# A change to a kernel

A Trainium2 kernel in Tile for eight cores. Each change is traced through the code before it is run; then its result is given, and at the end why.

## The inputs

From the reference program:

~~~python
D_MODEL = 1024
BATCH = 1
SEQ = 256
DEPTH = 2
N_MIXERS = 4
D_FF = 2816
BLOCK = 128
LN_EPS = 1e-5
RMS_EPS = 1e-6
NEG = -1e30
SWA_HEADS = 16
SWA_KV_HEADS = 4
SWA_HEAD_DIM = 64
SWA_WINDOW = 128
MLA_HEADS = 16
MLA_Q_LORA = 768
MLA_KV_LORA = 256
MLA_NOPE = 64
MLA_ROPE = 32
MLA_V = 64
ROPE_THETA = 10000.0
DSA_HEADS = 16
DSA_KV_HEADS = 4
DSA_HEAD_DIM = 64
IDX_HEADS = 8
IDX_DIM = 64
IDX_TOPK = 256
SB_HEADS = 16
SB_HEAD_DIM = 64
ALPHA = (2.0 * DEPTH) ** 0.25
BETA = (8.0 * DEPTH) ** -0.25
kernel_name = "interleaved_hybrid_swa_mla_dsa_stickbreak_macaron"
_drawn_inputs = setup_float32
def setup_float32(seed: int = 0) -> dict:
    key = jax.random.key(0)
    ks = iter(jax.random.split(key, 32))
    def dense(shape, fan_in, scale=1.0):
        return jax.random.normal(next(ks), shape, jnp.float32) * (scale * fan_in ** -0.5)
    def gain(shape):
        return 1.0 + 0.02 * jax.random.normal(next(ks), shape, jnp.float32)
    nA, nB, nC, nD = (_n_layers_of(m) for m in range(N_MIXERS))
    D = D_MODEL
    a_in = (SWA_HEADS + 2 * SWA_KV_HEADS) * SWA_HEAD_DIM
    b_in = MLA_Q_LORA + MLA_KV_LORA + MLA_ROPE
    c_in = (DSA_HEADS + 2 * DSA_KV_HEADS) * DSA_HEAD_DIM + IDX_HEADS * IDX_DIM + IDX_DIM + IDX_HEADS
    d_in = 3 * SB_HEADS * SB_HEAD_DIM
    return {
        "x": jax.random.normal(next(ks), (BATCH, SEQ, D), jnp.float32),
        "ffn1_w_gu": dense((DEPTH, D, 2 * D_FF), D),
        "ffn1_w_down": dense((DEPTH, D_FF, D), D_FF, BETA),
        "ffn2_w_gu": dense((DEPTH, D, 2 * D_FF), D),
        "ffn2_w_down": dense((DEPTH, D_FF, D), D_FF, BETA),
        "ln_g": gain((DEPTH, 3, D)),
        "ln_b": 0.02 * jax.random.normal(next(ks), (DEPTH, 3, D), jnp.float32),
        "a_w_in": dense((nA, D, a_in), D),
        "a_sinks": jax.random.normal(next(ks), (nA, SWA_HEADS), jnp.float32),
        "a_w_o": dense((nA, SWA_HEADS * SWA_HEAD_DIM, D), SWA_HEADS * SWA_HEAD_DIM, BETA),
        "b_w_in": dense((nB, D, b_in), D),
        "b_q_norm": gain((nB, MLA_Q_LORA)),
        "b_w_uq": dense((nB, MLA_Q_LORA, MLA_HEADS * (MLA_NOPE + MLA_ROPE)), MLA_Q_LORA),
        "b_kv_norm": gain((nB, MLA_KV_LORA)),
        "b_w_ukv": dense((nB, MLA_KV_LORA, MLA_HEADS * (MLA_NOPE + MLA_V)), MLA_KV_LORA),
        "b_w_o": dense((nB, MLA_HEADS * MLA_V, D), MLA_HEADS * MLA_V, BETA),
        "c_w_in": dense((nC, D, c_in), D),
        "c_w_o": dense((nC, DSA_HEADS * DSA_HEAD_DIM, D), DSA_HEADS * DSA_HEAD_DIM, BETA),
        "d_w_in": dense((nD, D, d_in), D),
        "d_w_o": dense((nD, SB_HEADS * SB_HEAD_DIM, D), SB_HEADS * SB_HEAD_DIM, BETA),
    }
def setup_float32(seed=0):
    import zlib
    import numpy as np
    out = dict(_drawn_inputs(seed))
    spreads = {}
    factors = {'a_sinks': 4.178, 'b_q_norm': 8.0, 'b_kv_norm': 8.0}
    for name, (base, spread) in spreads.items():
        noise = np.random.default_rng([zlib.crc32(name.encode()), seed]).standard_normal(out[name].shape)
        drawn = base * np.exp(spread * noise) if base else spread * noise
        out[name] = __import__('jax').numpy.asarray(drawn.astype(out[name].dtype))
    for name, factor in factors.items():
        out[name] = (out[name] * factor).astype(out[name].dtype)
    return out
def setup_inputs():
    return {k: jnp.asarray(v).astype(jnp.bfloat16) for k, v in setup_float32(0).items()}
~~~

## The kernel

This version passes the check below.

~~~python
import numpy as np
import concourse.bass as bass
from concourse import mybir
BF = mybir.dt.bfloat16
F32 = mybir.dt.float32
I32 = mybir.dt.int32
ALU = mybir.AluOpType
ACT = mybir.ActivationFunctionType
CORES = ("core_a", "core_b", "hbm")
ALPHA = (2.0 * 2) ** 0.25
LN_EPS = 1e-5
RMS_EPS = 1e-6
NEG = -1e30
FS = 352
KT = 8
def input_shard_spec():
    return {
        "ffn1_w_down": (None, CORES, None),
        "ffn2_w_down": (None, CORES, None),
        "a_sinks": (None, CORES),
        "a_w_o": (None, CORES, None),
        "b_w_uq": (None, None, CORES),
        "b_w_ukv": (None, None, CORES),
        "b_w_o": (None, CORES, None),
    }
def _tables():
    f = np.float32
    import ml_dtypes
    b16 = ml_dtypes.bfloat16
    slopes = np.array([2.0 ** (-8.0 * (i + 1) / 16) for i in range(16)], f)
    qi = np.arange(128)[:, None]
    kj = np.arange(256)[None, :]
    dist = qi + 128 - kj
    ok = (dist >= 0) & (dist < 128)
    bias = np.where(ok[None], -slopes[:, None, None] * dist[None].astype(f), f(NEG)).astype(f)
    bias = bias.reshape(8, 2, 128, 256).transpose(0, 2, 1, 3).copy()
    causal = np.where(dist >= 0, f(0), f(NEG)).astype(f)
    sel = np.zeros((8, 128, 16), f)
    for r in range(8):
        sel[r, 16 * r + np.arange(16), np.arange(16)] = 1
    mask = np.zeros((128, 2, 16), f)
    for p in range(128):
        mask[p, 0, p % 16] = 0.25
        mask[p, 1, p % 16] = 1.0
    bfc = np.concatenate([np.eye(128, dtype=f), mask.reshape(128, 32), np.zeros((128, 128), f)], 1)
    for i in range(32):
        bfc[i, 160 + 64 + i] = 1
        bfc[i, 160 + 96 + i] = 1
        bfc[32 + i, 160 + 64 + i] = 1
        bfc[32 + i, 160 + 96 + i] = 1
    pos = np.arange(256, dtype=f)
    inv = (10000.0 ** (-np.arange(0, 32, 2, dtype=f) / f(32))).astype(f)
    ang = pos[:, None] * inv[None]
    cos, sin = np.cos(ang).astype(f), np.sin(ang).astype(f)
    sc = f(96.0 ** -0.5)
    cs = np.full((128, 256), sc, f)
    cs[64:80] = cs[80:96] = cos.T * sc
    cs[96:112] = -sin.T * sc
    cs[112:128] = sin.T * sc
    kr = np.zeros((8, 32, 2, 2, 16), f)
    for r in range(8):
        for h in range(2):
            t = 128 * h + 16 * r + np.arange(16)
            kr[r, 0:16, 0, h] = kr[r, 16:32, 0, h] = cos[t].T
            kr[r, 0:16, 1, h] = -sin[t].T
            kr[r, 16:32, 1, h] = sin[t].T
    fc = np.concatenate([cs, causal], 1)
    return dict(bias=bias.reshape(8 * 128, 512), sel=sel.reshape(8 * 128, 16).astype(b16), bfc=bfc.astype(b16),
                fc=fc, kr=kr.reshape(8 * 32, 64))
def kernel(tc, ins, outs):
    nc = tc.nc
    out = outs[0]
    G = [list(range(8))]
    T = {k: nc.inline_tensor(v, name="tab_" + k) for k, v in _tables().items()}
    pid = nc.sync.partition_id()
    from contextlib import ExitStack
    with ExitStack() as es:
        wp = es.enter_context(tc.sbuf_pool(name="wts", bufs=1))
        ex = es.enter_context(tc.sbuf_pool(name="exch", bufs=1))
        wk = es.enter_context(tc.sbuf_pool(name="work", bufs=2))
        ps = es.enter_context(tc.psum_pool(name="ps", bufs=1))
        def pst(shape, tag, bufs, dt=F32):
            return ps.tile(shape, dt, tag=tag, name=tag, bufs=bufs)
        def wt(shape, name, dt=BF):
            return wp.tile(shape, dt, name=name)
        xs = wt([128, 2, 1024], "xs")
        bfc = wt([128, 288], "bfc")
        ident = bfc[:, 0:128]
        mask = [bfc[:, 128:144], bfc[:, 144:160]]
        emap = bfc[0:64, 160:288]
        selt = wt([128, 16], "selt")
        vecs = wt([104, 128], "vecs")
        gu = [wt([128, KT, 2, FS], f"gu{i}") for i in range(4)]
        dn = [wt([128, 3, 1024], f"dn{i}") for i in range(4)]
        aq = wt([128, KT, 128], "aq")
        ak = wt([128, KT, 2, 64], "ak")
        av = wt([128, KT, 64], "av")
        awo = wt([128, 1024], "awo")
        biasA = wt([128, 2, 256], "biasA", F32)
        sinkb = wt([128, 2], "sinkb")
        fc = wt([128, 512], "fc", F32)
        cs, causal = fc[:, 0:256], fc[:, 256:512]
        krt = wt([32, 2, 2, 16], "krt", F32)
        bw = wt([128, KT, 1088], "bw")
        uqs = wt([128, 6, 192], "uqs")
        ukvs = wt([128, 2, 256], "ukvs")
        bwo = wt([128, 1024], "bwo")
        gate = [None]
        def ld(o, i, eng=None):
            d = (eng or nc.sync).dma_start(out=o, in_=i)
            if gate[0] is not None:
                tc.add_manual_dep(d.ins, gate[0].ins.name, mybir.DependencyInfo(mybir.DependencyClass.Sync, mybir.DependencyReason.DATA), reason="paced load")
        def kp(ap):
            return ap.rearrange("(k p) f -> p k f", p=128)
        def gu_piece(i, c, n):
            l, src = i // 2, ins[("ffn1", "ffn2")[i % 2] + "_w_gu"]
            st = KT // n
            for g in range(2):
                ld(gu[i][:, c * st:(c + 1) * st, g, :], kp(src[l, c * st * 128:(c + 1) * st * 128, bass.ds(pid * FS + g * 8 * FS, FS)]))
        def dn_piece(i, m):
            l, src = i // 2, ins[("ffn1", "ffn2")[i % 2] + "_w_down"]
            M = 128 if m < 2 else 96
            ld(dn[i][0:M, m, :], src[l, 128 * m:128 * m + M, :])
        def L(f, *a):
            return lambda: f(*a)
        kvh = nc.sync.snap(pid // 2)
        aw = ins["a_w_in"]
        loads = {
            "aq": lambda: ld(aq[:], kp(aw[0, :, bass.ds(pid * 128, 128)])),
            "ak": lambda: ld(ak[:, :, 0, :], kp(aw[0, :, bass.ds(kvh * 64 + 1024, 64)])),
            "av": lambda: ld(av[:], kp(aw[0, :, bass.ds(kvh * 64 + 1280, 64)])),
            "awo": lambda: ld(awo[:], ins["a_w_o"][0, :, :]),
            "bias": lambda: ld(biasA[:].rearrange("p h k -> p (h k)"), T["bias"][bass.ds(pid * 128, 128), :]),
            "fc": lambda: ld(fc[:], T["fc"][:, :]),
            "krt": lambda: ld(krt[:].rearrange("p a b c -> p (a b c)"), T["kr"][bass.ds(pid * 32, 32), :]),
            "uq": lambda: ld(uqs[:], kp(ins["b_w_uq"][0, :, :])),
            "ukv": lambda: ld(ukvs[:], kp(ins["b_w_ukv"][0, :, :])),
            "bwo": lambda: ld(bwo[:], ins["b_w_o"][0, :, :]),
        }
        for k in range(KT):
            loads[f"bw{k}"] = L(lambda k: ld(bw[:, k, 0:1056], ins["b_w_in"][0, 128 * k:128 * k + 128, :]), k)
        for i in range(4):
            for c in range(4):
                loads[f"gu{i}.{c}"] = L(gu_piece, i, c, 4)
            for m in range(3):
                loads[f"dn{i}.{m}"] = L(dn_piece, i, m)
        rx2 = [[ex.tile([128, 1024], BF, name=f"rx{s}_{h}") for h in range(2)] for s in range(2)]
        rx = [rx2[s % 2] for s in range(6)]
        agA = [[ex.tile([128, 8, 8, 16], BF, name=f"ag{s}_{h}") for h in range(2)] for s in range(2)]
        agM = [ex.tile([128, 8, 11, 16], BF, name=f"agm_{h}") for h in range(2)]
        ag = [agA[0], agA[1], agA[0], agM, agA[1]]
        fin = [ex.tile([128, 1024], BF, name=f"fin{h}") for h in range(2)]
        pay = []
        for h in range(2):
            p = ex.tile([128, 11, 16], BF, name=f"pay{h}")
            nc.gpsimd.memset(p[:], 0.0)
            pay.append(p)
        onesd = wt([128, 128], "onesd")
        nc.gpsimd.memset(onesd[:], 1.0 / 1024)
        warm = wt([128, 512], "warm")
        nc.vector.memset(warm[:], 0.0)
        ones = wt([128, 128], "ones")
        nc.gpsimd.memset(ones[:], 1.0)
        bva = wt([128, 48], "bva", F32)
        alltiles = [t[:] for row in [*rx2, *agA, agM, fin] for t in row]
        cc = es.enter_context(tc.collective(replica_groups=G, shared_outs=alltiles, sems=24))
        sem_i = [0]
        def send(dst, src, **pat):
            s = cc.sems[sem_i[0]]
            sem_i[0] += 1
            inc = cc.remote_dma_broadcast_einops(dst[:], src[:], remote_sem=s, **pat)
            cc.wait_inc(s, inc, acquire=[dst[:]])
        for h in range(2):
            ld(xs[:, h, :], ins["x"][0, 128 * h:128 * h + 128, :])
        ld(bfc[:], T["bfc"][:, :], nc.scalar)
        gu_piece(0, 0, 4)
        ld(selt[:], T["sel"][bass.ds(pid * 128, 128), :])
        for c in range(1, 4):
            gu_piece(0, c, 4)
        for m in range(3):
            dn_piece(0, m)
        vT = wt([128, 104], "vT", F32)
        nsink = wt([128, 2], "nsink", F32)
        uq = wt([128, 6, 2, 128], "uq")
        uqv = uqs[:].rearrange("p k (h f) -> p k h f", h=2)
        wkn = wt([128, 2, 2, 128], "wkn")
        ukv4 = ukvs[:].rearrange("p k (h f) -> p k h f", h=2)
        def load_vecs():
            for k, lo, n in (("ln_g", 0, 48), ("ln_b", 48, 48), ("b_q_norm", 96, 6), ("b_kv_norm", 102, 2)):
                v = ins[k][:, :, :] if n == 48 else ins[k][:, :]
                ld(vecs[lo:lo + n, :], v.flatten().rearrange("(a p) -> a p", p=128))
            ld(sinkb[:], ins["a_sinks"][0:1, :].broadcast_to([128, 2]))
        def prep_vecs():
            vps = pst([128, 104], "g", 4, BF)
            nc.tensor.transpose(vps[:], vecs[:], ident[0:104, 0:104])
            nc.scalar.copy(vT[:], vps[:])
            nc.gpsimd.tensor_scalar(bva[:], vT[:, 48:96], ALPHA, None, ALU.mult)
            nc.gpsimd.tensor_scalar(nsink[:], sinkb[:], -1.0, None, ALU.mult)
        def prep_swa():
            nc.gpsimd.tensor_copy(ak[:, :, 1, :], ak[:, :, 0, :])
        def prep_mla():
            nc.gpsimd.memset(wkn[:], 0.0)
            nc.gpsimd.tensor_copy(bw[:, :, 1056:1072], bw[:, :, 1040:1056])
            nc.gpsimd.tensor_copy(bw[:, :, 1072:1088], bw[:, :, 1024:1040])
            nc.gpsimd.tensor_copy(wkn[:, :, :, 0:64], ukv4[:, :, :, 0:64])
            nc.gpsimd.tensor_copy(uq[:, :, :, 96:112], uqv[:, :, :, 80:96])
            nc.gpsimd.tensor_copy(uq[:, :, :, 112:128], uqv[:, :, :, 64:80])
            nc.gpsimd.tensor_copy(uq[:, :, :, 0:96], uqv)
        res = [None, None]
        xT = [wt([128, KT, 128], f"xT{h}") for h in range(2)]
        def prologue(h):
            tp = [pst([128, 4, 128], "d", 2, BF) for _ in range(2)]
            for k in range(KT):
                nc.tensor.transpose(tp[k // 4][:, k % 4, :], xs[:, h, 128 * k:128 * k + 128], ident)
            nc.vector.tensor_copy(xT[h][:, 0:4, :], tp[0][:])
            nc.scalar.copy(xT[h][:, 4:8, :], tp[1][:])
        def own_residual(h):
            rp = pst([128, KT, 16], "y", 2)
            for k in range(KT):
                nc.tensor.matmul(rp[:, k, :], lhsT=xs[:, h, 128 * k:128 * k + 128], rhs=selt[:], start=True, stop=True)
            r = wk.tile([128, 2, KT, 16], BF, name=f"res{h}")
            nc.scalar.mul(r[:, 0], rp[:], ALPHA)
            nc.vector.scalar_tensor_tensor(r[:, 1], rp[:], ALPHA, r[:, 0], ALU.mult, ALU.subtract)
            res[h] = r
        first = [None]
        def mm(*a, **k):
            i = nc.tensor.matmul(*a, **k)
            if first[0] is None:
                first[0] = i
            return i
        def partial_out(s, h, pd):
            sb = wk.tile([128, 1024], BF, name=f"part{h}", bufs=1)
            nc.vector.tensor_copy(sb[:, 0:512], pd[0][:])
            nc.scalar.copy(sb[:, 512:1024], pd[1][:])
            send(rx[s][h], sb, rearrange="R (S a) f -> S (R a) f")
        MS = [128, 128, 96]
        def act_gate(g, m):
            M = MS[m]
            th = wk.tile([128, 128], F32, name="th", bufs=3)
            nc.scalar.activation(th[0:M, :], g, ACT.Tanh, scale=0.5)
            w = wk.tile([128, 128], F32, name="w", bufs=3)
            nc.vector.scalar_tensor_tensor(w[0:M, :], th[0:M, :], 1.0, g, ALU.add, ALU.mult)
            return w
        def act_up(w, u, m):
            ht = wk.tile([128, 128], BF, name="ht", bufs=6)
            nc.vector.tensor_tensor(ht[0:MS[m], :], w[0:MS[m], :], u, ALU.mult)
            return ht
        def ffn(i, s, h, x, k_outer=False):
            hts = []
            def wgu(k, e, m):
                return gu[i][:, k, e, 128 * m:128 * m + MS[m]]
            if k_outer:
                gs = [pst([128, 2, 128], "g", 4) for _ in range(3)]
                for k in range(KT):
                    for m in range(3):
                        for e in range(2):
                            mm(gs[m][0:MS[m], e, :], lhsT=wgu(k, e, m), rhs=x(k), start=(k == 0 and e == 0), stop=(k == KT - 1 and e == 1))
                yield
                ws = [act_gate(gs[m][0:MS[m], 0, :], m) for m in range(3)]
                for m in range(3):
                    hts.append(act_up(ws[m], gs[m][0:MS[m], 1, :], m))
                yield
            else:
                for m in range(3):
                    g, u = [pst([128, 128], "g", 4) for _ in range(2)]
                    for k in range(KT):
                        mm(g[0:MS[m], :], lhsT=wgu(k, 0, m), rhs=x(k), start=(k == 0), stop=(k == KT - 1))
                    for k in range(KT):
                        mm(u[0:MS[m], :], lhsT=wgu(k, 1, m), rhs=x(k), start=(k == 0), stop=(k == KT - 1))
                    yield
                    w = act_gate(g[0:MS[m], :], m)
                    if m == 2:
                        yield
                    hts.append(act_up(w, u[0:MS[m], :], m))
                    yield
            pd = [pst([128, 512], "d", 2) for _ in range(2)]
            for ms in ((0, 1), (2,)):
                for n in range(2):
                    for m in ms:
                        mm(pd[n][:], lhsT=hts[m][0:MS[m], :], rhs=dn[i][0:MS[m], m, 512 * n:512 * n + 512], start=(m == 0), stop=(m == 2))
            yield
            partial_out(s, h, pd)
            yield
        def rsqrt_tiles(n):
            return [wk.tile([128, n], F32, name=f"nr_{c}{n}", bufs=4) for c in "yabdr"]
        def rsqrt_head(v, y, a):
            nc.vector.tensor_scalar(y[:].bitcast(I32), v[:].bitcast(I32), -0.5, 1596981248.0, ALU.mult, ALU.add)
            nc.vector.scalar_tensor_tensor(a[:], y[:], 0.668156087398529, y[:], ALU.mult, ALU.mult)
        def rsqrt_tail(y, b, d, r):
            nc.vector.scalar_tensor_tensor(d[:], b[:], -2.078683976856639, b[:], ALU.add, ALU.mult)
            nc.vector.scalar_tensor_tensor(r[:], d[:], 1.9424988349539405, y[:], ALU.add, ALU.mult)
        ypt = [None, None]
        def residual(h):
            ypt[h] = pst([128, 10, 16], "y", 2)[:]
            for e in range(2):
                mm(ypt[h][:, 0:KT, :].rearrange("p k a -> p (k a)"), lhsT=ident, rhs=res[h][:, e].rearrange("p k a -> p (k a)"), start=(e == 0), stop=False, skip_group_check=True)
        def reduce_partials(s, h, mk):
            residual(h)
            yp = ypt[h]
            for k in range(KT):
                mm(yp[:, k, :], lhsT=rx[s][h][:, 128 * k:128 * k + 128], rhs=mk, start=False, stop=(k == KT - 1), skip_group_check=True)
            return yp
        def normalize(yp, li):
            yy = wk.tile([128, KT, 2, 16], BF, name="yy")
            nc.vector.tensor_copy(yy[:, :, 0, :], yp[:, 0:KT, :])
            nc.scalar.activation(yy[:, :, 1, :], yp[:, 0:KT, :], ACT.Square)
            yield
            st = yp[:, KT:KT + 2, :]
            for k in range(KT):
                mm(st, lhsT=onesd[:], rhs=yy[:, k, :, :], start=(k == 0), stop=(k == KT - 1))
            yield
            msq = wk.tile([128, 16], F32, name="msq")
            nc.scalar.activation(msq[:], st[:, 0, :], ACT.Square)
            mu = wk.tile([128, 1, 16], F32, name="mu")
            nc.scalar.copy(mu[:, 0, :], st[:, 0, :])
            v = wk.tile([128, 16], F32, name="v")
            nc.vector.scalar_tensor_tensor(v[:], st[:, 1, :], LN_EPS, msq[:], ALU.add, ALU.subtract)
            cen = wk.tile([128, KT, 16], F32, name="cen")
            cg = wk.tile([128, KT, 16], F32, name="cg")
            gv = vT[:, 8 * li:8 * li + 8].unsqueeze(2).broadcast_to([128, KT, 16])
            bv = vT[:, 48 + 8 * li:56 + 8 * li].unsqueeze(2).broadcast_to([128, KT, 16])
            y, a, b, d, r = rsqrt_tiles(16)
            rsqrt_head(v, y, a)
            nc.vector.tensor_tensor(cen[:], yp[:, 0:KT, :], mu[:].broadcast_to([128, KT, 16]), ALU.subtract)
            nc.vector.tensor_tensor(b[:], a[:], v[:], ALU.mult)
            nc.vector.tensor_tensor(cg[:], cen[:], gv, ALU.mult)
            yield
            rsqrt_tail(y, b, d, r)
            yield
            xn = wk.tile([128, KT, 16], F32, name="xn")
            nc.vector.tensor_tensor(xn[:], cg[:], r[:].unsqueeze(1).broadcast_to([128, KT, 16]), ALU.mult)
            return xn, bv
        def split_res(h, ra):
            r = wk.tile([128, 2, KT, 16], BF, name=f"res{h}")
            nc.gpsimd.tensor_copy(r[:, 0], ra[:])
            nc.gpsimd.tensor_tensor(r[:, 1], ra[:], r[:, 0], ALU.subtract)
            res[h] = r
        def norm_send(s, h, mk, li):
            yp = reduce_partials(s, h, mk)
            yield
            xn, bv = yield from normalize(yp, li)
            xb = wk.tile([128, KT, 16], BF, name="xb")
            nc.vector.tensor_tensor(xb[:], xn[:], bv, ALU.add)
            send(ag[s][h], xb, repeat="R p k a -> S p R k a")
            xa = wk.tile([128, KT, 16], F32, name="xa")
            nc.gpsimd.tensor_scalar(xa[:], xn[:], ALPHA, None, ALU.mult)
            ra = wk.tile([128, KT, 16], F32, name="ra")
            nc.gpsimd.tensor_tensor(ra[:], xa[:], bva[:, 8 * li:8 * li + 8].unsqueeze(2).broadcast_to([128, KT, 16]), ALU.add)
            split_res(h, ra)
            yield
        def norm_mla(s, h, mk, li):
            yp = reduce_partials(s, h, mk)
            yield
            xn, bv = yield from normalize(yp, li)
            r = wk.tile([128, KT, 16], F32, name="rf")
            nc.vector.tensor_tensor(r[:], xn[:], bv, ALU.add)
            ra = wk.tile([128, KT, 16], F32, name="ra")
            nc.gpsimd.tensor_scalar(ra[:], r[:], ALPHA, None, ALU.mult)
            split_res(h, ra)
            xo = wk.tile([128, KT, 2, 16], BF, name="xo")
            nc.vector.tensor_copy(xo[:, :, 0, :], r[:])
            nc.vector.tensor_tensor(xo[:, :, 1, :], r[:], xo[:, :, 0, :], ALU.subtract)
            yield
            cp = pst([128, 10, 2, 16], "g", 4)
            for t in range(10):
                c0, M = (128 * t, 128) if t < 8 else (1024 + 32 * (t - 8), 32)
                for k in range(KT):
                    mm(cp[0:M, t], lhsT=bw[:, k, c0:c0 + M], rhs=xo[:, k], start=(k == 0), stop=(k == KT - 1))
            yield
            cl = wk.tile([128, 10, 16], F32, name="cl")
            nc.scalar.copy(cl[:, 0:8], cp[:, 0:8, 1, :])
            nc.scalar.copy(cl[0:32, 8:10], cp[0:32, 8:10, 1, :])
            c = wk.tile([128, 10, 16], F32, name="c")
            nc.vector.tensor_tensor(c[:, 0:8], cl[:, 0:8], cp[:, 0:8, 0, :], ALU.add)
            sq = wk.tile([128, KT, 16], BF, name="sq")
            nc.vector.tensor_tensor(sq[:], c[:, 0:8], c[:, 0:8], ALU.mult)
            cgm = wk.tile([128, KT, 16], F32, name="cgm")
            nc.gpsimd.tensor_tensor(cgm[:], c[:, 0:8], vT[:, 96:104].unsqueeze(2).broadcast_to([128, KT, 16]), ALU.mult)
            nc.vector.tensor_tensor(c[0:32, 8:10], cl[0:32, 8:10], cp[0:32, 8:10, 0, :], ALU.add)
            yield
            sp = pst([128, 2, 16], "g", 4)
            for t in range(6):
                mm(sp[:, 0, :], lhsT=ones[:], rhs=sq[:, t, :], start=(t == 0), stop=(t == 5))
            for t in range(6, 8):
                mm(sp[:, 1, :], lhsT=ones[:], rhs=sq[:, t, :], start=(t == 6), stop=(t == 7))
            yield
            hr = wk.tile([128, 32], F32, name="hr")
            nc.vector.tensor_scalar(hr[:, 0:16], sp[:, 0, :], 1.0 / 768, RMS_EPS, ALU.mult, ALU.add)
            nc.vector.tensor_scalar(hr[:, 16:32], sp[:, 1, :], 1.0 / 256, RMS_EPS, ALU.mult, ALU.add)
            kr = wk.tile([32, 3, 16], F32, name="kr")
            nc.gpsimd.tensor_tensor(kr[:, 0:2], c[0:32, 8:10], krt[:, :, h, :], ALU.mult)
            nc.gpsimd.tensor_tensor(kr[:, 2], kr[:, 0], kr[:, 1], ALU.add)
            nc.gpsimd.tensor_copy(pay[h][0:32, 10, :], kr[:, 2])
            klo = wk.tile([32, 16], F32, name="klo")
            nc.gpsimd.tensor_tensor(klo[:], kr[:, 2], pay[h][0:32, 10, :], ALU.subtract)
            nc.gpsimd.tensor_copy(pay[h][32:64, 10, :], klo[:])
            y, a, b, d, rr = rsqrt_tiles(32)
            rsqrt_head(hr, y, a)
            nc.vector.tensor_tensor(b[:], a[:], hr[:], ALU.mult)
            rsqrt_tail(y, b, d, rr)
            ckf = wk.tile([128, 2, 16], F32, name="ckf")
            nc.vector.tensor_tensor(ckf[:], cgm[:, 6:8], rr[:, 16:32].unsqueeze(1).broadcast_to([128, 2, 16]), ALU.mult)
            nc.scalar.copy(pay[h][:, 6:8], ckf[:])
            nc.vector.tensor_tensor(pay[h][:, 0:6], cgm[:, 0:6], rr[:, 0:16].unsqueeze(1).broadcast_to([128, 6, 16]), ALU.mult)
            nc.vector.tensor_tensor(pay[h][:, 8:10], ckf[:], pay[h][:, 6:8], ALU.subtract)
            send(ag[s][h], pay[h], repeat="R p k a -> S p R k a")
            yield
        def softmax_pv(h, S, bias, init, V, wo, s, sink):
            nk = h + 1
            P = wk.tile([128, 2, 256], BF, name="P")
            for hd in range(2):
                sb = wk.tile([128, 256], F32, name="sb", bufs=4)
                nm = wk.tile([128, 1], F32, name="nm", bufs=4)
                nc.vector.tensor_tensor_reduce(sb[:, 0:128 * nk], S[hd][:, 0:128 * nk], bias(hd), -1.0, init(hd), ALU.add, ALU.min, nm[:])
                sm = wk.tile([128, 1], F32, name="sm", bufs=4)
                pu = wk.tile([128, 256], BF, name="pu", bufs=4)
                nc.scalar.activation(pu[:, 0:128 * nk], sb[:, 0:128 * nk], ACT.Exp, bias=nm[:], scale=-1.0, accum_out=sm[:])
                if sink:
                    se = wk.tile([128, 1], F32, name="se", bufs=4)
                    nc.scalar.activation(se[:], nsink[:, hd:hd + 1], ACT.Exp, bias=nm[:], scale=-1.0)
                    nc.vector.tensor_tensor(sm[:], sm[:], se[:], ALU.add)
                rc = wk.tile([128, 1], F32, name="rc", bufs=4)
                nc.vector.reciprocal(rc[:], sm[:])
                nc.vector.tensor_scalar(P[:, hd, 0:128 * nk], pu[:, 0:128 * nk], rc[:], None, ALU.mult)
            yield
            pt = [pst([128, nk, 128], "g", 4, BF) for _ in range(2)]
            pts = wk.tile([128, 2, 2, 128], BF, name="pts")
            for hd in range(2):
                for kb in range(nk):
                    nc.tensor.transpose(pt[hd][:, kb, :], P[:, hd, 128 * kb:128 * kb + 128], ident)
            yield
            nc.vector.tensor_copy(pts[:, 0, 0:nk, :], pt[0][:])
            nc.scalar.copy(pts[:, 1, 0:nk, :], pt[1][:])
            yield
            op = pst([128, 128], "g", 4)
            for hd in range(2):
                for kb in range(nk):
                    mm(op[64 * hd:64 * hd + 64, :], lhsT=V(kb, hd), rhs=pts[:, hd, kb, :], start=(kb == 0), stop=(kb == nk - 1))
            yield
            oT = wk.tile([128, 128], BF, name="oT")
            nc.scalar.copy(oT[:], op[:])
            yield
            pd = [pst([128, 512], "d", 2) for _ in range(2)]
            for n in range(2):
                mm(pd[n][:], lhsT=oT[:], rhs=wo[:, 512 * n:512 * n + 512], start=True, stop=True)
            yield
            partial_out(s, h, pd)
            yield
        kTa = wt([128, 256], "kTa")
        Va = wt([128, 2, 64], "Va")
        def swa(s, h, x):
            qk = pst([128, 2, 128], "g", 4)
            for e, w in ((0, aq), (1, ak)):
                for k in range(KT):
                    lw = w[:, k, :] if e == 0 else w[:, k, :, :].rearrange("p d f -> p (d f)")
                    mm(qk[:, e, :], lhsT=lw, rhs=x(k), start=(k == 0), stop=(k == KT - 1))
            vtp = pst([64, 128], "g", 4)
            for k in range(KT):
                mm(vtp[:], lhsT=av[:, k, :], rhs=x(k), start=(k == 0), stop=(k == KT - 1))
            yield
            qT = wk.tile([128, 128], BF, name="qT")
            nc.scalar.mul(qT[:], qk[:, 0, :], 0.125)
            nc.vector.tensor_copy(kTa[:, 128 * h:128 * h + 128], qk[:, 1, :])
            vts = wk.tile([64, 128], BF, name="vts")
            nc.scalar.copy(vts[:], vtp[:])
            yield
            nk = h + 1
            S = []
            for hd in range(2):
                sp = pst([128, 256], "g", 4)
                mm(sp[:, 0:128 * nk], lhsT=qT[64 * hd:64 * hd + 64, :], rhs=kTa[64 * hd:64 * hd + 64, 0:128 * nk], start=True, stop=True)
                S.append(sp)
            vp = pst([128, 64], "g", 4, BF)
            nc.tensor.transpose(vp[:], vts[:], ident[0:64, 0:64])
            yield
            nc.scalar.copy(Va[:, h, :], vp[:])
            off = 128 * (1 - h)
            yield from softmax_pv(h, S, lambda hd: biasA[:, hd, off:256], lambda hd: nsink[:, hd:hd + 1], lambda kb, hd: Va[:, kb, :], awo, s, True)
        kTb = wt([128, 2, 256], "kTb", F32)
        Vb = wt([128, 2, 128], "Vb")
        def mla(s, h):
            e = ag[s - 1][h]
            kp_ = pst([128, 2, 128], "g", 4)
            for hd in range(2):
                for t in range(4):
                    mm(kp_[:, hd, :], lhsT=wkn[:, t % 2, hd, :], rhs=e[:, :, 6 + t, :], start=(t == 0), stop=False)
                mm(kp_[:, hd, :], lhsT=emap, rhs=e[0:64, :, 10, :], start=False, stop=True)
            nc.scalar.copy(kTb[:, :, 128 * h:128 * h + 128], kp_[:])
            ckv = wk.tile([128, 2, 8, 16], BF, name="ckv")
            for t in range(2):
                nc.gpsimd.tensor_copy(ckv[:, t], e[:, :, 6 + t, :])
            qp = pst([128, 2, 128], "g", 4)
            for hd in range(2):
                for t in range(6):
                    mm(qp[:, hd, :], lhsT=uq[:, t, hd, :], rhs=e[:, :, t, :], start=(t == 0), stop=(t == 5))
            qT = wk.tile([128, 2, 128], F32, name="qTb")
            nc.vector.tensor_tensor(qT[:], qp[:], cs[:, 128 * h:128 * h + 128].unsqueeze(1).broadcast_to([128, 2, 128]), ALU.mult)
            vp = pst([128, 128], "g", 4)
            for t in range(2):
                mm(vp[:], lhsT=ckv[:, t].rearrange("p r a -> p (r a)"), rhs=ukv4[:, t, :, 64:128], start=(t == 0), stop=(t == 1))
            nc.scalar.copy(Vb[:, h, :], vp[:])
            yield
            nk = h + 1
            S = []
            for hd in range(2):
                sp = pst([128, 256], "g", 4)
                mm(sp[:, 0:128 * nk], lhsT=qT[:, hd, :], rhs=kTb[:, hd, 0:128 * nk], start=True, stop=True)
                S.append(sp)
            yield
            off = 128 * (1 - h)
            yield from softmax_pv(h, S, lambda hd: causal[:, off:256], lambda hd: 3.0e38, lambda kb, hd: Vb[:, kb, 64 * hd:64 * hd + 64], bwo, s, False)
        def norm_out(s, h, mk, li):
            yp = reduce_partials(s, h, mk)
            yield
            xn, bv = yield from normalize(yp, li)
            xb = wk.tile([128, KT, 16], BF, name="xb")
            nc.vector.tensor_tensor(xb[:], xn[:], bv, ALU.add)
            yield
            fp = pst([16, 1024], "g", 4, BF)
            for k in range(KT):
                nc.tensor.transpose(fp[:, 128 * k:128 * k + 128], xb[:, k, :], ident)
            yield
            fo = wk.tile([16, 1024], BF, name="fo")
            nc.vector.tensor_copy(fo[:, 0:512], fp[:, 0:512])
            nc.scalar.copy(fo[:, 512:1024], fp[:, 512:1024])
            send(fin[h], fo, repeat="R a f -> S (R a) f")
            nc.sync.dma_start(out=out[0, 128 * h:128 * h + 128, :], in_=fin[h][:])
            yield
        def program(h):
            x = [lambda k: xT[h][:, k, :]] + [(lambda k, s=s: ag[s][h][:, :, k, :]) for s in range(5)]
            yield from ffn(0, 0, h, x[0], k_outer=(h == 0))
            yield from norm_send(0, h, mask[0], 0)
            yield from swa(1, h, x[1])
            yield from norm_send(1, h, mask[1], 1)
            yield from ffn(1, 2, h, x[2])
            yield from norm_send(2, h, mask[0], 2)
            yield from ffn(2, 3, h, x[3])
            yield from norm_mla(3, h, mask[0], 3)
            yield from mla(4, h)
            yield from norm_send(4, h, mask[1], 4)
            yield from ffn(3, 5, h, x[5])
            yield from norm_out(5, h, mask[0], 5)
        plan = """
        A:GU prep_vecs A:a B:F0 B:a0 A:D B:F1 B:a1 A:P B:F2 B:w2 B:h2
        A:R A:y aq ak av prep_swa B:D A:S A:L1 A:L2 A:L3 awo bias B:P
        A:Q gu1.0 gu1.1 A:q
        B:R B:y gu1.2 gu1.3
        A:SC B:S B:L1 A:SM B:L2 B:L3 dn1.0
        A:PT A:pc A:PV A:oc A:WO A:P
        B:Q B:q dn1.1 dn1.2 gu2.0
        A:R A:y gu2.1 gu2.2
        B:SC A:S A:L1 B:SM A:L2 A:L3 gu2.3
        B:PT B:pc B:PV B:oc B:WO B:P
        A:F0 A:a0 B:R B:y A:F1 dn2.0 B:S A:a1 B:L1 A:F2 A:w2 B:L2 A:h2 B:L3 A:D A:P
        dn2.1 dn2.2
        B:F0 B:a0 A:R A:y B:F1 bw0 bw1 A:S B:a1 A:L1 B:F2 B:w2 A:L2 B:h2 A:L3 B:D B:P
        bw2 bw3
        A:F0 A:a0 B:R B:y A:F1 bw4 bw5 B:S A:a1 B:L1 A:F2 A:w2 B:L2 A:h2 B:L3 A:D A:P
        bw6 bw7
        B:F0 B:a0 A:R A:y B:F1 uq ukv A:S B:a1 A:L1 B:F2 B:w2 A:L2 B:h2 A:L3 prep_mla B:D fc krt A:C A:c B:P A:C2 A:c2 bwo
        A:KQ gu3.0 gu3.1
        B:R B:y A:SC B:S A:SM B:L1 B:L2 B:L3 A:PT A:pc A:PV A:oc A:WO A:P B:C B:c gu3.2 gu3.3
        B:C2 B:c2 A:R A:y dn3.0 dn3.1 dn3.2
        A:S A:L1 A:L2 A:L3 B:KQ B:SC B:SM A:F0 A:a0 B:PT B:pc B:PV B:oc B:WO B:P A:F1 A:a1 A:F2 A:w2 A:h2
        A:D B:R B:y A:P B:S B:L1 B:L2 B:L3
        B:F0 B:a0 A:R A:y B:F1 A:S B:a1 A:L1 B:F2 B:w2 A:L2 B:h2 A:L3 B:D B:P A:O A:o B:R B:y B:S B:L1 B:L2 B:L3 B:O B:o
        """
        progs = {"A": program(0), "B": program(1)}
        preps = {"prep_vecs": prep_vecs, "prep_swa": prep_swa, "prep_mla": prep_mla}
        ET = mybir.EngineType
        with tc.manual_schedule(engines={ET.PE, ET.SP, ET.DVE, ET.Activation, ET.Pool}):
            wu = pst([128, 512], "g", 4)
            for _ in range(14):
                nc.tensor.matmul(wu[:], lhsT=onesd[:], rhs=warm[:], start=True, stop=True)
            prologue(0)
            prologue(1)
            own_residual(0)
            own_residual(1)
            load_vecs()
            for w in plan.split():
                if ":" in w:
                    first[0] = None
                    next(progs[w[0]])
                    if first[0] is not None:
                        gate[0] = first[0]
                elif w in preps:
                    preps[w]()
                else:
                    loads[w]()
            for p in progs.values():
                assert next(p, "end") == "end"
~~~

## The check

Each version is built for the chip and then run in the instruction-level simulator with its race detector on. The run must end, and the outputs must be finite and agree with the reference within bounds. A version can fail by a data race, a semaphore race, a deadlock, NaN or inf, wrong values, a read of memory that it has not written, or a refusal by the build. The simulator fills memory that was never written with NaN and refuses most reads of bytes that still belong to an earlier tile. Tile gives a tile its slot at its first write; tiles of one tag take their slots in the order in which the code first writes them, while other ready work may be reordered; a deadlock over slots is found when the kernel is built.

## Change 1, to the kernel above

~~~diff
--- before.py
+++ after.py
@@ -196,6 +196,10 @@
             nc.scalar.copy(vT[:], vps[:])
             nc.gpsimd.tensor_scalar(bva[:], vT[:, 48:96], ALPHA, None, ALU.mult)
             nc.gpsimd.tensor_scalar(nsink[:], sinkb[:], -1.0, None, ALU.mult)
+        def filler(n):
+            wu = pst([128, 512], "g", 4)
+            for _ in range(n):
+                nc.tensor.matmul(wu[:], lhsT=onesd[:], rhs=warm[:], start=True, stop=True)
         def prep_swa():
             nc.gpsimd.tensor_copy(ak[:, :, 1, :], ak[:, :, 0, :])
         def prep_mla():
@@ -342,6 +346,7 @@
             xb = wk.tile([128, KT, 16], BF, name="xb")
             nc.vector.tensor_tensor(xb[:], xn[:], bv, ALU.add)
             send(ag[s][h], xb, repeat="R p k a -> S p R k a")
+            yield
             xa = wk.tile([128, KT, 16], F32, name="xa")
             nc.gpsimd.tensor_scalar(xa[:], xn[:], ALPHA, None, ALU.mult)
             ra = wk.tile([128, KT, 16], F32, name="ra")
@@ -354,12 +359,13 @@
             xn, bv = yield from normalize(yp, li)
             r = wk.tile([128, KT, 16], F32, name="rf")
             nc.vector.tensor_tensor(r[:], xn[:], bv, ALU.add)
+            xo = wk.tile([128, KT, 2, 16], BF, name="xo")
+            nc.vector.tensor_copy(xo[:, :, 0, :], r[:])
+            nc.vector.tensor_tensor(xo[:, :, 1, :], r[:], xo[:, :, 0, :], ALU.subtract)
+            yield
             ra = wk.tile([128, KT, 16], F32, name="ra")
             nc.gpsimd.tensor_scalar(ra[:], r[:], ALPHA, None, ALU.mult)
             split_res(h, ra)
-            xo = wk.tile([128, KT, 2, 16], BF, name="xo")
-            nc.vector.tensor_copy(xo[:, :, 0, :], r[:])
-            nc.vector.tensor_tensor(xo[:, :, 1, :], r[:], xo[:, :, 0, :], ALU.subtract)
             yield
             cp = pst([128, 10, 2, 16], "g", 4)
             for t in range(10):
@@ -542,28 +548,28 @@
             yield from norm_out(5, h, mask[0], 5)
         plan = """
         A:GU prep_vecs A:a B:F0 B:a0 A:D B:F1 B:a1 A:P B:F2 B:w2 B:h2
-        A:R A:y aq ak av prep_swa B:D A:S A:L1 A:L2 A:L3 awo bias B:P
+        A:R A:y aq ak av prep_swa B:D A:S A:L1 A:L2 A:L3 awo bias B:P A:X
         A:Q gu1.0 gu1.1 A:q
         B:R B:y gu1.2 gu1.3
         A:SC B:S B:L1 A:SM B:L2 B:L3 dn1.0
-        A:PT A:pc A:PV A:oc A:WO A:P
+        A:PT A:pc A:PV A:oc A:WO A:P B:X
         B:Q B:q dn1.1 dn1.2 gu2.0
         A:R A:y gu2.1 gu2.2
         B:SC A:S A:L1 B:SM A:L2 A:L3 gu2.3
-        B:PT B:pc B:PV B:oc B:WO B:P
-        A:F0 A:a0 B:R B:y A:F1 dn2.0 B:S A:a1 B:L1 A:F2 A:w2 B:L2 A:h2 B:L3 A:D A:P
+        B:PT B:pc B:PV B:oc B:WO B:P A:X *4
+        A:F0 A:a0 B:R B:y A:F1 dn2.0 B:S A:a1 B:L1 A:F2 A:w2 B:L2 A:h2 B:L3 A:D A:P B:X *6
         dn2.1 dn2.2
-        B:F0 B:a0 A:R A:y B:F1 bw0 bw1 A:S B:a1 A:L1 B:F2 B:w2 A:L2 B:h2 A:L3 B:D B:P
+        B:F0 B:a0 A:R A:y B:F1 bw0 bw1 A:S B:a1 A:L1 B:F2 B:w2 A:L2 B:h2 A:L3 B:D B:P A:X *6
         bw2 bw3
-        A:F0 A:a0 B:R B:y A:F1 bw4 bw5 B:S A:a1 B:L1 A:F2 A:w2 B:L2 A:h2 B:L3 A:D A:P
+        A:F0 A:a0 B:R B:y A:F1 bw4 bw5 B:S A:a1 B:L1 A:F2 A:w2 B:L2 A:h2 B:L3 A:D A:P B:X *6
         bw6 bw7
-        B:F0 B:a0 A:R A:y B:F1 uq ukv A:S B:a1 A:L1 B:F2 B:w2 A:L2 B:h2 A:L3 prep_mla B:D fc krt A:C A:c B:P A:C2 A:c2 bwo
+        B:F0 B:a0 A:R A:y B:F1 uq ukv A:S B:a1 A:L1 B:F2 B:w2 A:L2 B:h2 A:L3 B:D fc krt A:C A:c B:P A:X A:C2 A:c2 prep_mla bwo
         A:KQ gu3.0 gu3.1
-        B:R B:y A:SC B:S A:SM B:L1 B:L2 B:L3 A:PT A:pc A:PV A:oc A:WO A:P B:C B:c gu3.2 gu3.3
+        B:R B:y A:SC B:S A:SM B:L1 B:L2 B:L3 A:PT A:pc A:PV A:oc A:WO A:P B:X B:C B:c gu3.2 gu3.3
         B:C2 B:c2 A:R A:y dn3.0 dn3.1 dn3.2
-        A:S A:L1 A:L2 A:L3 B:KQ B:SC B:SM A:F0 A:a0 B:PT B:pc B:PV B:oc B:WO B:P A:F1 A:a1 A:F2 A:w2 A:h2
+        A:S A:L1 A:L2 A:L3 B:KQ B:SC B:SM A:F0 A:a0 B:PT B:pc B:PV B:oc B:WO B:P A:X A:F1 A:a1 A:F2 A:w2 A:h2
         A:D B:R B:y A:P B:S B:L1 B:L2 B:L3
-        B:F0 B:a0 A:R A:y B:F1 A:S B:a1 A:L1 B:F2 B:w2 A:L2 B:h2 A:L3 B:D B:P A:O A:o B:R B:y B:S B:L1 B:L2 B:L3 B:O B:o
+        B:X B:F0 B:a0 A:R A:y B:F1 A:S B:a1 A:L1 B:F2 B:w2 A:L2 B:h2 A:L3 B:D B:P A:O A:o B:R B:y B:S B:L1 B:L2 B:L3 B:O B:o
         """
         progs = {"A": program(0), "B": program(1)}
         preps = {"prep_vecs": prep_vecs, "prep_swa": prep_swa, "prep_mla": prep_mla}
@@ -583,6 +589,8 @@
                     next(progs[w[0]])
                     if first[0] is not None:
                         gate[0] = first[0]
+                elif w[0] == "*":
+                    filler(int(w[1:]))
                 elif w in preps:
                     preps[w]()
                 else:
~~~

### Trace

1. The diff, in order.
   - New `filler(n)`: one PSUM tile, tag "g" (4 slots), and n matmuls from `onesd` and `warm`.
   - `norm_send`: a `yield` after `send(ag[s][h], ...)`, so `xa`, `ra` and `split_res` form a stage of their own.
   - `norm_mla`: `xo` moves ahead of `ra`/`split_res`, with a `yield` between them.
   - The plan: `A:X`/`B:X` entries, `*4`/`*6` entries, and `prep_mla` moved from before `B:D` to after `A:c2`.
   - The dispatcher: a branch for words beginning with "*".

2. Stage counts. Each plan word with a colon calls `next` once, and the label's text is not read. Does every added `yield` have a matching word? `norm_send` runs for s = 0, 1, 2, 4 and `norm_mla` once, so five extra calls are needed per program. A:X stands after `B:P` on the second line, before `*4`, before one `*6`, between `A:c` and `A:C2`, and before `A:F1`: five. B:X stands after `A:P` on the fifth line, before two `*6`, before `B:C`, and before the last `B:F0`: five. The final assertion is met.

3. Some labels slip by one stage. After `A:L3` of layer 3 the five following A words run these segments: `A:C` runs `ra` and `split_res`; `A:c` runs the `cp` matmuls; `A:X` runs `cl`, `c`, `sq`, `cgm`; `A:C2` runs the `sp` sums; `A:c2` runs `hr` through `send`. Near s = 4, `A:F0` runs the residual split, `A:a0` the first FFN matmuls, and `A:X` the gate stage. The order inside each generator is kept, so the slip by itself changes no dataflow.

4. The delayed residual. Could `residual(h)` read an old `res[h]`? For A at s = 0 the split runs at `A:X` on the second line, and the next `A:R` is four lines later. For B at s = 0, `B:X` on the fifth line precedes the `B:R` beside `A:F0`. At s = 1 and 2 the X entries precede the next FFN of the same half, hence its R. At layer 3, `A:C` and `B:X` set `res` before the R of s = 4, and at s = 4 the split is done before the `norm_out` R. Each read gets the newly assigned handle, and Tile orders the Pool write before the PE read.

5. Slots of `xn` (2, shared by both halves). Now `xn` is read later, by `nc.gpsimd.tensor_scalar(xa[:], xn[:], ...)`. From A's L2 tail to A's split, at most one B `xn` could intervene; for instance B's `xn` at s = 0 is written after A's X. A third first write before a pending read does not occur: a half cannot write its next `xn` without passing through its own split. Two halves, two slots; no cycle forms. `rf` is written only once per half, so its two slots suffice.

6. The filler. `wu` is [128, 512] F32, 2048 bytes, one bank, as for the other "g" tiles. Each matmul has `start=True, stop=True`, so it reads no old PSUM contents. Are four older "g" tiles still awaiting a reader issued later? At `*4`, B has finished `WO` and `P`, A has just split, and the `oT` copy has read B's last "g" tile. At each `*6` the half just run has passed its D and P, after its h2 stage consumed the last `u`, and the other half has left L3, whose statistics are in the "y" tag. No pending "g" reader sits after the filler. `onesd` and `warm` were set by memsets before the warmup. The filler calls `nc.tensor.matmul` directly, so `gate` is untouched.

7. The dispatcher. `*4` has no colon, so it reaches `w[0] == "*"` and gives `filler(4)`. The lookup in `loads` is not reached, so nothing fails there.

8. The moved `prep_mla`. What does it write, and who reads that first? It writes `wkn`, the reordered `uq`, and
   `nc.gpsimd.tensor_copy(bw[:, :, 1056:1072], bw[:, :, 1040:1056])` and
   `nc.gpsimd.tensor_copy(bw[:, :, 1072:1088], bw[:, :, 1024:1040])`.
   `wkn` and `uq` are first read in `mla`, at `A:KQ`, which still follows. For `bw` the readers are in `norm_mla`.

9. The reader by hand: `c0, M = (128 * t, 128) if t < 8 else (1024 + 32 * (t - 8), 32)`. For t = 0 the columns are 0:128, for t = 7 they are 896:1024, for t = 8 they are 1024:1056, and for t = 9 they are 1056:1088. The loads write `bw[:, k, 0:1056]`, so t = 0 to 8 are covered. Columns 1056:1088 have one writer, the two copies in `prep_mla`.

10. The order. On the changed line A's `cp` matmuls run at `A:c`, while `prep_mla` comes after `A:c2`. The kernel sits inside `manual_schedule` over PE and Pool, and Tile derives dependencies from traced accesses: a read traced before the write becomes a write-after-read edge, so Pool's copy waits for the matmul and not the reverse. Does something else fill 1056:1088? `bw` is in the `bufs=1` pool under its own name and has no memset; `bw0` to `bw7` stop at 1056. So eight matmuls with t = 9 take `lhsT=bw[:, k, 1056:1088]` from bytes no instruction has written, on every schedule.

11. What follows. Were that read let through, NaN weights would reach `cp[0:32, 9]`, then `c`, `kr[:, 1]` through `krt`, `kr[:, 2]`, and `pay[0][0:32, 10, :]`, which is broadcast. B's half runs its `cp` after `prep_mla` and is sound by itself.

12. Weighing. Steps 2 to 7 close. Step 10 is certain on all eight cores and precedes any consequence; the unwritten read at t = 9 is met first, and NaN downstream would be the same fault seen later. The expected failure is the read of memory never written.

Verdict before the run: it reads memory that it has not written, or goes out of bounds (chance of passing: 3 in 100).

### Result

The version read memory that it had not written, or went out of bounds.

~~~text
concourse.bass_interp.WorkerFailure: Worker process crashed during simulation: 1 (exit code 1), 2 (exit code 1), 3 (exit code 1), 4 (exit code 1), 5 (exit code 1), 6 (exit code 1), 8 (exit code 1)
Worker 1 raised RuntimeError: Attempt to read data for sbuf tensor bw_128 (id: 26) accessed memory that's uninitialized
(The other workers' errors are in this exception's `raised`, and on stderr.)
~~~

## Trying a fix

Steps 9 and 10 found it: `bw_128` is likely the tile `bw`, and the unwritten columns are 1056:1088, read at t = 9 during `A:c`. A repair must trace the copies in `prep_mla` before that word; placing it after `A:C` keeps the residual split ahead on Pool.

~~~diff
--- before.py
+++ after.py
@@ -564,5 +564,5 @@
         A:F0 A:a0 B:R B:y A:F1 bw4 bw5 B:S A:a1 B:L1 A:F2 A:w2 B:L2 A:h2 B:L3 A:D A:P B:X *6
         bw6 bw7
-        B:F0 B:a0 A:R A:y B:F1 uq ukv A:S B:a1 A:L1 B:F2 B:w2 A:L2 B:h2 A:L3 B:D fc krt A:C A:c B:P A:X A:C2 A:c2 prep_mla bwo
+        B:F0 B:a0 A:R A:y B:F1 uq ukv A:S B:a1 A:L1 B:F2 B:w2 A:L2 B:h2 A:L3 B:D fc krt A:C prep_mla A:c B:P A:X A:C2 A:c2 bwo
         A:KQ gu3.0 gu3.1
         B:R B:y A:SC B:S A:SM B:L1 B:L2 B:L3 A:PT A:pc A:PV A:oc A:WO A:P B:X B:C B:c gu3.2 gu3.3
~~~

Both column copies now precede every t = 9 matmul, and their sources and `uqs`, `ukvs` are loaded earlier, so the read is covered. No tile or stage is added. The remaining risk is a hidden slot fault: near s = 4, A's two pending "g" tiles overlap B's two `pt` tiles, exactly four, and `op` then needs the slot of a freed `pt`. A free slot exists, so passing is likely. Chance of passing: 85 in 100.

The patched version passed the check.

The run confirms that `prep_mla` before `A:c` closes the read; the patched version was not run on a chip. The patch cures the fault. It gives up most of that word's delay: the `wkn` and `uq` work, first read at `A:KQ`, is again issued ahead of A's `cp` stage, though still after `B:D`. Just before `A:C` would serve the copies too.

## Why change 1 failed

The rule, from the code and Tile's dependency tracking: in straight-line code that Tile tracks (no run-time loop, no `tile_critical` body), a write traced after a read of the same bytes can only wait for it, never feed it. In the kernel before the change, `prep_mla` stood ahead of `A:C`, which then issued the `cp` matmuls itself.

A chip would be harmed too: by the code, A's second rotary term would be computed from whatever those SBUF bytes held, and broadcast in `pay[0]`. Not run.

The trace in hindsight. The forecast was right. Steps 8 to 10 decided it.

The stage counts of step 2 are borne out by the patched version, which keeps the filler and every X word and passes; nor did the order in step 4 or the "g" tiles of step 6 bring a failure there. Some line numbers in steps 2 and 4 are false: B's first X is on the sixth line of the plan, not the fifth, and the `A:R` that follows A's first X is six lines later, not four; the order that these steps rest on is unchanged.

To carry over. When a preparation step that writes several buffers is moved later in an issue plan, check the first reader of each buffer separately, by column range, counting the generator stages rather than trusting the plan's labels.
